# A change to a kernel

A Trainium2 kernel in raw Bass. Each change is traced through the code before it is run; then its result is given, and at the end why.

## The inputs

From the reference program:

~~~python
D_MODEL = 1024
BATCH = 1
SEQ = 512
DEPTH = 2
HEAD_DIM = 64
QBLOCK = 128
N_A = 8
N_B = 8
N_B_KV = 2
WINDOW = 128
N_C = 8
N_IDX = 8
D_IDX = 32
TOPK_MAX = 256
N_D = 8
Q_LORA = 256
KV_LORA = 128
QK_NOPE = 64
QK_ROPE = 32
V_DIM = 64
ROPE_THETA = 10000.0
REL_BUCKETS = 32
REL_MAX_EXACT = 16
REL_MAX_DIST = 128
REL_SLOTS = N_B + N_C
D_FF = 4 * D_MODEL
EPS = 1e-6
EVEN_SIZES = (N_A * HEAD_DIM, N_A * HEAD_DIM, N_A * HEAD_DIM, N_A,
              N_B * HEAD_DIM, N_B_KV * HEAD_DIM, N_B_KV * HEAD_DIM)
EVEN_IN = sum(EVEN_SIZES)
EVEN_OUT = N_A * HEAD_DIM + N_B * HEAD_DIM
ODD_SIZES = (N_C * HEAD_DIM, HEAD_DIM, HEAD_DIM,
             N_IDX * D_IDX, D_IDX, N_IDX,
             Q_LORA, KV_LORA, QK_ROPE)
ODD_IN = sum(ODD_SIZES)
ODD_OUT = N_C * HEAD_DIM + N_D * V_DIM
kernel_name = "hybrid_fox_swa_dsa_mla_trunk"
_drawn_inputs = setup_inputs
def setup_inputs(seed: int = 0) -> dict:
    key = jax.random.key(seed)
    ks = jax.random.split(key, 20)
    NE = (DEPTH + 1) // 2
    NO = DEPTH // 2
    f32 = jnp.float32
    def nrm(k, shape, fan_in):
        return jax.random.normal(k, shape, f32) * (fan_in ** -0.5)
    def gain(k, shape):
        return 1.0 + 0.02 * jax.random.normal(k, shape, f32)
    return {
        "x": jax.random.normal(ks[0], (BATCH, SEQ, D_MODEL), f32),
        "norm_mix_e": gain(ks[1], (NE, D_MODEL)),
        "w_in_e": nrm(ks[2], (NE, D_MODEL, EVEN_IN), D_MODEL),
        "b_forget": 2.0 + 0.5 * jax.random.normal(ks[3], (NE, N_A), f32),
        "sink_logits": 0.5 * jax.random.normal(ks[4], (NE, N_B), f32),
        "w_out_e": nrm(ks[5], (NE, EVEN_OUT, D_MODEL), EVEN_OUT),
        "norm_mix_o": gain(ks[6], (NO, D_MODEL)),
        "w_in_o": nrm(ks[7], (NO, D_MODEL, ODD_IN), D_MODEL),
        "norm_cq": gain(ks[8], (NO, Q_LORA)),
        "norm_ckv": gain(ks[9], (NO, KV_LORA)),
        "w_uq": nrm(ks[10], (NO, Q_LORA, N_D * (QK_NOPE + QK_ROPE)), Q_LORA),
        "w_ukv": nrm(ks[11], (NO, KV_LORA, N_D * (QK_NOPE + V_DIM)), KV_LORA),
        "w_out_o": nrm(ks[12], (NO, ODD_OUT, D_MODEL), ODD_OUT),
        "norm_mlp": gain(ks[13], (DEPTH, D_MODEL)),
        "w_mlp1": nrm(ks[14], (DEPTH, D_MODEL, D_FF), D_MODEL),
        "w_mlp2": nrm(ks[15], (DEPTH, D_FF, D_MODEL), D_FF),
        "rel_bias": 0.5 * jax.random.normal(ks[16], (REL_BUCKETS, REL_SLOTS), f32),
        "norm_final": gain(ks[17], (D_MODEL,)),
    }
def setup_inputs(seed=0):
    import zlib
    import numpy as np
    out = dict(_drawn_inputs(seed))
    spreads = {}
    factors = {'norm_mix_e': 4.436,
     'sink_logits': 8.0,
     'norm_mix_o': 5.97,
     'norm_cq': 8.0,
     'norm_ckv': 8.0,
     'norm_final': 2.868}
    for name, (base, spread) in spreads.items():
        noise = np.random.default_rng([zlib.crc32(name.encode()), seed]).standard_normal(out[name].shape)
        drawn = base * np.exp(spread * noise) if base else spread * noise
        out[name] = __import__('jax').numpy.asarray(drawn.astype(out[name].dtype))
    for name, factor in factors.items():
        out[name] = (out[name] * factor).astype(out[name].dtype)
    return out
~~~

## The kernel

This version passes the check below. Parts that the changes do not touch are left out, as marked.

~~~python
from contextlib import ExitStack
import numpy as np
import concourse.bass as bass
# ... lines 4 to 9 stand in the diff
P = 128
D = 1024
KT = D // P
S = 512
NQ = S // P
DFF = 4 * D
GROUPS = DFF // D
EPS = 1e-6
NEG = -1e30
TAKEN = -3e38
HD = 64
NH = 8
# ... lines 22 to 27 stand in the diff
EVEN_IN, ODD_IN = 2312, 1352
C_LEN, B_LEN = S + P - 1, 2 * W + P - 1
def shape_constants():
    def bucket(n):
        nf = np.float32(max(n, MAX_EXACT)) / np.float32(MAX_EXACT)
        large = MAX_EXACT + int(np.float32(np.log(nf)) / np.float32(np.log(MAX_DIST / MAX_EXACT))
                                * np.float32(BUCKETS - MAX_EXACT))
        return n if n < MAX_EXACT else min(large, BUCKETS - 1)
    onehot = np.zeros((BUCKETS + 1, 1024), np.float32)
# ... lines 37 to 42 left out
    ident = np.eye(P, dtype=np.float32)
    hot = np.zeros((P, NH), np.float32)
    for q in range(4):
        hot[32 * q:32 * q + NH] = np.eye(NH)
    pos = np.arange(S, dtype=np.float32)
    inv = (np.float32(10000.0) ** (-np.arange(0, ROPE, 2, dtype=np.float32) / np.float32(ROPE))).astype(np.float32)
# ... lines 49 to 60 stand in the diff
ADD_BEFORE = {k: sum(NORM_TILES[:i]) - i for i, k in enumerate(NORMS)}
XG_BEFORE = {"mix_e": 0, "mlp0": KT, "mix_o": 2 * KT, "mlp1": 3 * KT, "final": 4 * KT}
def slab_plan():
# ... lines 64 to 69 left out
EVEN, ODD = slab_plan()
# ... lines 71 to 74 left out
N_OUT1 = N_IN1 + len(ODD)
# ... lines 76 to 80 left out
def trunk(nc, x, norm_mix_e, w_in_e, b_forget, sink_logits, w_out_e, norm_mix_o, w_in_o, norm_cq, norm_ckv,
          w_uq, w_ukv, w_out_o, norm_mlp, w_mlp1, w_mlp2, rel_bias, norm_final,
          c_onehot, c_fixed, c_rope, out):
    with ExitStack() as ctx:
        def sb(name, shape, dt=F32):
            return ctx.enter_context(nc.sbuf_tensor(name, shape, dt))
        def sem(name):
            return ctx.enter_context(nc.semaphore(name))
        bank = [ctx.enter_context(nc.psum_tensor(f"bank{i}", [P, 512], F32)) for i in range(8)]
# ... lines 90 to 96 left out
        rstd = sb("rstd", [P, S])
        rstd_q = sb("rstd_q", [P, S])
        rstd_k = sb("rstd_k", [P, S])
        sqsum = sb("sqsum", [P, S])
        sq = sb("sq", [P, 2, S])
        tbuf = sb("tbuf", [P, 2, S])
        probs = sb("probs", [P, 2, 1280])
        probT_h = sb("probT_h", [P, 1280], F32R)
        probT_l = sb("probT_l", [P, 1280], F32R)
        strip_raw = sb("strip_raw", [P, 2, S])
# ... lines 107 to 118 stand in the diff
        bfor = sb("bfor", [NH, 1])
        negmax = sb("negmax", [P, 2, 4])
        expsum = sb("expsum", [P, 2, 4])
        rsum = sb("rsum", [P, 2, 4])
# ... lines 123 to 130 stand in the diff
            at[0] += words
            assert at[0] <= USIZE, at[0]
            return ur[:, at[0] - words:at[0]]
        def tiles(n, w=S):
            return take(n * w).rearrange("p (n w) -> p n w", n=n)
# ... lines 136 to 140 left out
        fl = take(S)
        gb = take(S)
        gf = tiles(2)
        qb = (xh[:, 4:8, :], xl[:, 4:8, :])
        at[0] = 0
        hid = (tiles(KT), tiles(KT))
        at[0] = 0
        wuq = (tiles(2, 1024), tiles(2, 1024))
        wuk = (take(512), take(512))
        wuv = (take(512), take(512))
        cq = (tiles(2), tiles(2))
        ckv = (take(S), take(S))
        qd = (tiles(2), tiles(2))
        kd = (tiles(2), tiles(2))
# ... lines 155 to 166 stand in the diff
        uq_raw = praw[:, 0:1536].rearrange("p (k n) -> p k n", k=2)
        ukv_raw = praw[:, 1536:2560]
        x_tok = praw[:, 0:2048].rearrange("p (a n) -> p a n", a=2)
# ... lines 170 to 172 left out
        g_rows = rstd_q[0:N_GAIN, 0:P]
        table = rstd_q[0:BUCKETS + 1, P:P + 2 * NH]
        w_scaled = rstd_q[0:N_IDX, :]
        kr32 = strip_raw[64:96, 1, :]
        raw_loaded = [sem("raw_loaded0"), sem("raw_loaded1")]
        consts_loaded = sem("consts_loaded")
# ... lines 179 to 187 left out
        w_hi = sem("w_hi")
        w_lo = sem("w_lo")
        slab_done = sem("slab_done")
        slab_taken = sem("slab_taken")
        p_hi = sem("p_hi")
        p_lo = sem("p_lo")
# ... lines 194 to 203 left out
        h_hi = sem("h_hi")
        h_lo = sem("h_lo")
        step_v = sem("step_v")
# ... lines 207 to 213 stand in the diff
        rsum_ready = sem("rsum_ready")
        probs_ready = sem("probs_ready")
        pt_ready = sem("pt_ready")
# ... lines 217 to 228 left out
        wi_scaled = sem("wi_scaled")
# ... lines 230 to 235 left out
        mask_ready = sem("mask_ready")
# ... lines 237 to 242 left out
        dq_taken = sem("dq_taken")
        dq_t = sem("dq_t")
        dq_hi = sem("dq_hi")
        dq_lo = sem("dq_lo")
# ... lines 247 to 257 left out
        class Steps:
# ... lines 259 to 266 left out
            def link(self, ins):
                self.done(ins)
                self.wait()
# ... lines 270 to 286 left out
        def units(j):
            if attention(j) == "B":
                return [(0, 0, 0, 130, 0), (1, 0, 130, 258, 130), (2, 1, 0, 258, 388), (3, 2, 0, 258, 646)]
            return [(0, 0, 0, 128, 0), (2, 0, 128, 384, 128), (1, 1, 0, 256, 512), (3, 2, 0, 512, 768)]
        def unit_of(j, blk):
            return [u for u in units(j) if u[0] == blk][0]
        def attention(j):
            return "ABDC"[j // NH]
# ... lines 295 to 300 left out
        PT_COL = {3: 0, 4: 512, 5: 1024}
# ... lines 302 to 316 left out
        def _(sp):
            def load_slab(n, src=None):
                if n >= 2:
                    sp.wait_ge(w_hi, n - 1)
                    sp.wait_ge(w_lo, n - 1)
                if n == NAR:
                    w = w_in_o[0]
                    dst = raw[:, n % 2, :].rearrange("p (k n) -> p k n", k=KT)
                    for c0, c1, d0 in ((896, 960, 0), (1320, 1352, 64), (1336, 1352, 96), (1320, 1336, 112)):
                        sp.dma_start(dst[:, :, d0:d0 + c1 - c0],
                                     w[:, c0:c1].rearrange("(k p) n -> p k n", p=P)).then_inc(raw_loaded[n % 2], 16)
# ... lines 328 to 331 left out
                sp.dma_start(dst, src).then_inc(raw_loaded[n % 2], 16)
            def load_mlp_group(layer, n0, g):
# ... lines 334 to 336 left out
                for s in range(2 * KT):
                    sp.wait_ge(w_hi, base + (s - 1))
                    sp.wait_ge(w_lo, base + (s - 1))
# ... lines 340 to 346 left out
                    sp.dma_start(dst, src).then_inc(raw_loaded[slot], 16)
            def load_mlp(layer, n0):
                with sp.Fori(0, GROUPS) as g:
                    load_mlp_group(layer, n0, g)
            def load_strip(j):
                slot = j % 2
                if attention(j - 2) in "BC":
                    sp.wait_ge(prep_ready, prep_rank(j - 2) + 1)
                if attention(j) == "B":
                    row, off, width, c0 = j % NH, C_LEN, 2 * W, 2
                else:
                    row, off, width, c0 = NH + j % NH, 0, S, 0
# ... lines 359 to 365 stand in the diff
                             ("mlp1", norm_mlp[1]), ("final", norm_final), ("cq", norm_cq[0]), ("ckv", norm_ckv[0])):
                rows = src.shape[0] // P
                sp.dma_start(g_rows[GAIN[key]:GAIN[key] + rows, :], src.rearrange("(t p) -> t p", p=P))\
                    .then_inc(consts_loaded, 16)
            load_slab(0)
            load_slab(1)
            sp.dma_start(table[0:BUCKETS, :], rel_bias).then_inc(consts_loaded, 16)
            sp.dma_start(onehot, c_onehot).then_inc(consts_loaded, 16)
            sp.dma_start(rope[:, :], c_rope).then_inc(consts_loaded, 16)
            sp.dma_start(bfor[:, :], b_forget.rearrange("a h -> h a")).then_inc(consts_loaded, 16)
            sp.dma_start(sink_in[:, :], sink_logits.to_broadcast([P, NH])).then_inc(consts_loaded, 16)
            for a in range(2, NQ):
                sp.wait_ge(x_turned, 2 * (a - 1))
                sp.dma_start(x_tok[:, a % 2, :], x[0, P * a:P * (a + 1), :]).then_inc(x_loaded[a % 2], 16)
            sp.wait_ge(bias_copied, 1)
            sp.dma_start(bias_rows, bias_out).then_inc(bias_stored, 16)
            for n in range(2, N_OUT0 + 2):
                load_slab(n)
            sp.wait_ge(bias_stored, 16)
            for j in range(NH, 2 * NH):
                load_strip(j)
            sp.wait_ge(pt_ready, pt_before(2 * NH))
            sp.dma_start(uq_raw, w_uq[0].rearrange("(k p) n -> p k n", p=P)).then_inc(low_loaded, 16)
            sp.dma_start(ukv_raw, w_ukv[0]).then_inc(low_loaded, 16)
# ... lines 390 to 394 left out
            sp.wait_ge(kr_ready, 1)
# ... lines 396 to 400 left out
            for a in range(NQ):
                sp.wait_ge(fin_v, a + 1)
                sp.wait_ge(fin_a, a + 1)
                sp.dma_start(out[0, P * a:P * (a + 1), :], otok[:, a % 2, :]).then_inc(out_stored[a % 2], 16)
            for a in range(2):
                sp.wait_ge(out_stored[a], 32)
        @block.tensor
        def _(pe):
            mm = nc.tensor.matmul
# ... lines 410 to 413 left out
            def slab(n, slot, dst, acts, tile_wait=None, width=P):
                pe.wait_ge(w_hi, n + 1)
                pe.wait_ge(w_lo, n + 1)
# ... lines 417 to 423 left out
            def sum_squares(norm):
# ... lines 425 to 429 left out
                mm(bank[0][:, :], ones[:, :], sqsum[:, :], start=True, stop=True).then_inc(sum_ready, 1)
# ... lines 431 to 453 left out
            def scores(j):
# ... lines 455 to 458 left out
                if kind == "D":
                    pe.wait_ge(dq_lo, 2 * (h + 1))
                if j == NH:
                    pe.wait_ge(p_lo, len(EVEN))
                if j == 3 * NH:
                    pe.wait_ge(mask_ready, 1)
                if j == 2 * NH:
                    pe.wait_ge(dv_lo, 4)
                for i, (blk, b, col, width, _) in enumerate(units(j)):
# ... lines 468 to 472 left out
                    if kind == "B":
# ... lines 474 to 476 left out
                        c0 = 0 if width == 258 else 128
# ... lines 478 to 480 left out
                        else:
                            mm(dst[:, 0:2], flip_r[:, :], strip_h[:, slot, 0:2], start=True, stop=False)
                            mm(dst[:, 0:2], flip_r[:, :], strip_l[:, slot, 0:2], start=False, stop=True)
                            mm(dst[:, 2:130], flip_r[:, :], strip_h[:, slot, 130:258], start=True, stop=False)
                            mm(dst[:, 2:130], flip_r[:, :], strip_l[:, slot, 130:258], start=False, stop=False)
# ... lines 486 to 489 left out
                    else:
                        dst = bank[b][:, col:col + width]
                        if kind == "A":
                            t = h // 2
# ... lines 494 to 504 stand in the diff
                            mm(dst, flip_r[:, :], strip_h[:, slot, off:S], start=True, stop=False)
# ... lines 506 to 512 stand in the diff
                        last.then_inc(scores_ready, 1)
            def turn_probs(j):
# ... lines 515 to 517 left out
                if j == 2 * NH:
                    pe.wait_ge(slab_taken, N_OUT1)
                pe.wait_ge(probs_ready, 4 * (j + 1))
                done = None
                parts = pt_parts(j)
                for i, (kt, b, col, q0, nq) in enumerate(parts):
# ... lines 524 to 529 left out
                    for q in range(q0, q0 + nq, P):
                        blk = q // P
                        _, _, _, width, pcol = unit_of(j, blk)
# ... lines 533 to 540 left out
            def values(j):
# ... lines 542 to 544 left out
                for i, (kt, b, col, q0, nq) in enumerate(pt_parts(j)):
                    k = [bb for bb, _ in pt_banks(j)].index(b)
                    pe.wait_ge(pt_lo, pt_before(j) + k + 1)
                    pc = PT_COL[b] + col
# ... lines 549 to 557 left out
            def latent_head(h):
                pe.wait_ge(dq_taken, 2 * h) if h else None
                for k in range(2):
                    last = product(bank[7][:, :], (wuq[0][:, k, P * h:P * (h + 1)], wuq[1][:, k, P * h:P * (h + 1)]),
                                   (cq[0][:, k, :], cq[1][:, k, :]), start=k == 0, stop=k == 1)
                last.then_inc(dq_ready, 1)
                pe.wait_ge(dq_taken, 2 * h + 1)
                product(bank[7][0:64, :], (wuk[0][:, HD * h:HD * (h + 1)], wuk[1][:, HD * h:HD * (h + 1)]),
                        ckv).then_inc(dq_ready, 1)
# ... lines 567 to 585 left out
            pe.wait_ge(consts_loaded, 16 * N_CONST)
            pe.wait_ge(memsets_done, 1)
            for a in range(NQ):
# ... lines 589 to 597 left out
                if a == 1:
                    nc.tensor.transpose(bank[4][:, 0:N_GAIN], g_rows, ident[0:N_GAIN, 0:N_GAIN]).then_inc(gains_turned, 1)
# ... lines 600 to 602 left out
            for n in range(N_OUT0):
# ... lines 604 to 613 left out
                prev = EVEN[n - 1][0] if n else ""
                if prev in ("va0", "va1", "va2", "va3", "vb"):
                    v = [e[0] for e in EVEN if e[0][0] == "v"].index(prev)
# ... lines 617 to 623 stand in the diff
            mlp(N_MLP0, 0, "mlp0")
            for i in range(3):
                n = N_IN1 + i
# ... lines 627 to 630 left out
            pe.wait_ge(wi_scaled, 1)
            for a in range(NQ):
                last = nc.tensor.transpose(bank[3][:, 8 * a:8 * a + 8], w_scaled[:, P * a:P * (a + 1)],
                                           ident[0:8, 0:8])
            last.then_inc(wi_turned, 1)
            pe.wait_ge(p_lo, len(EVEN) + 3)
            for i in range(N_IDX):
                r = 32 * (i % 4)
                for blk in (1, 2, 3):
# ... lines 640 to 643 left out
                    product(bank[blk - 1][:, 0:w], (qi[0][r:r + 32, i // 4, qs], qi[1][r:r + 32, i // 4, qs]),
                            (ki[0][r:r + 32, 0:w], ki[1][r:r + 32, 0:w])).then_inc(idx_ready, 1)
            for i in range(3, len(ODD)):
# ... lines 647 to 652 left out
                if i == 6:
                    pe.wait_ge(relu_ready, 3 * N_IDX)
# ... lines 655 to 665 left out
            pe.wait_ge(p_lo, len(EVEN) + 7)
# ... lines 667 to 694 left out
        def _(act):
            def copy(dst, src, scale=1.0):
                return nc.scalar.activation(dst, src, ACT.Copy, scale=scale)
            def split(slot, loaded, free, width=P):
# ... lines 699 to 701 left out
                copy(wh[:, slot, 0:KT * width], raw[:, slot, 0:KT * width]).then_inc(w_hi, 1)
# ... lines 703 to 717 left out
            def root(norm, dst):
                act.wait_ge(rec_ready, NORMS.index(norm) + 1)
                nc.scalar.activation(dst, sq[:, 1, :], ACT.Sqrt).then_inc(root_ready, 1)
            def normed_hi(norm, m):
                copy(xh[:, m, :], xT[:, m, :], gain[:, GAIN[norm] + m:GAIN[norm] + m + 1]).then_inc(xg_hi, 1)
            def projected(p, name, n):
                t = tbuf[:, n % 2, :]
                if name[0] == "v":
# ... lines 726 to 733 left out
                    else:
                        i = int(name[2])
                        last = copy(va[0][:, :, P * i:P * (i + 1)], b)
                    last.then_inc(p_hi, 1)
# ... lines 738 to 741 left out
                elif name == "kb":
                    for kv in range(2):
                        for d in range(2):
# ... lines 745 to 755 stand in the diff
                    act.wait_ge(vt_ready, 6)
                    b = bank[3][:, :].rearrange("p (a c) -> p a c", a=NQ)
                    for d in range(2):
                        last = copy(vc[0][:, :, HD * d:HD * (d + 1)], b[:, :, HD:P])
                    last.then_inc(p_hi, 1)
                elif name[0:2] == "cq" or name == "ckv":
# ... lines 762 to 765 left out
                    copy(cq[0][:, m, :] if norm == "cq" else ckv[0], t, gain[:, g:g + 1]).then_inc(p_hi, 1)
                else:
                    i = int(name[2])
                    dst = {"ka": ka, "qa": qa, "qb": qb, "qc": qc, "qi": qi}[name[0:2]][0][:, i, :]
                    copy(dst, t).then_inc(p_hi, 1)
            def forget_gate(p):
# ... lines 772 to 777 left out
                copy(fl[0:NH, :], rstd_q[0:NH, :]).then_inc(p_hi, 1)
            def hidden(n, slot, H):
                act.wait_ge(h32, H + 1)
                copy(hid[0][:, slot, :], sq[:, slot % 2, :]).then_inc(h_hi, 1)
            def mlp_group(n0, H0, g, norm=None):
                for s in range(2 * KT):
# ... lines 784 to 789 left out
                    elif norm:
                        m = s - KT
                        square(norm, m, xT[:, m, :], (slab_taken, n + 1))
                        if norm == "final":
                            copy(xT[:, m, :], xT[:, m, :], gain[:, GAIN[norm] + m:GAIN[norm] + m + 1]).then_inc(xg_hi, 1)
# ... lines 795 to 801 left out
            def strip(j):
# ... lines 803 to 809 left out
                copy(strip_h[:, slot, 0:width], strip_raw[:, slot, 0:width]).then_inc(strip_hi_ready, 1)
            def heads(first, last):
                for s in head_steps(first, last):
                    if first <= s + 3 < last and attention(s + 3) in "BC":
                        strip(s + 3)
                    if s >= first:
                        for k, (b, w) in enumerate(pt_banks(s)):
# ... lines 817 to 819 left out
                            copy(probT_h[:, PT_COL[b]:PT_COL[b] + w], bank[b][:, 0:w]).then_inc(pt_hi, 1)
                    if first <= s + 2 < last:
# ... lines 822 to 825 left out
                        us = units(j)
# ... lines 827 to 833 left out
                    if s >= first:
                        tile, r = out_tile(s)
                        act.wait_ge(o_ready, s + 1)
                        copy(xh[r:r + HD, tile, :], bank[6][r:r + HD, :]).then_inc(o_hi, 1)
                    if first <= s + 3 < last and attention(s + 3) == "D":
                        h, slot = (s + 3) % NH, (s + 3) % 2
                        act.wait_ge(dq_t, h + 1)
                        copy(qd[0][0:96, slot, :], tbuf[0:96, 0, :]).then_inc(dq_hi, 1)
                        act.wait_ge(dq_taken, 2 * h + 2)
                        copy(kd[0][0:HD, slot, :], tbuf[0:HD, 1, :]).then_inc(dq_hi, 1)
# ... lines 844 to 848 left out
                    square(norm, m, xT[:, m, :], (slab_taken, n + 1))
                for m in range(KT):
                    normed_hi(norm, m)
# ... lines 852 to 860 stand in the diff
                    copy(xT[:, 4 * half:4 * half + 4, P * a:P * (a + 1)],
                         bank[2 * (a % 2) + half][:, :].rearrange("p (k c) -> p k c", k=4)).then_inc(x_copied, 1)
            act.wait_ge(gains_turned, 1)
            copy(gain[:, :], bank[4][:, 0:N_GAIN]).then_inc(setup_act, 1)
            act.wait_ge(bias_made, 1)
            for c in range(2):
                last = copy(bias_out[:, 512 * c:512 * (c + 1)], bank[5 + c][0:2 * NH, :])
# ... lines 868 to 904 left out
            copy(wuv[0].rearrange("p (h c) -> p h c", c=HD), kv3[:, :, HD:P]).then_inc(low_hi, 1)
# ... lines 906 to 908 left out
            for i in range(N_IDX):
                for blk in (1, 2, 3):
                    c0, w = SC[blk]
# ... lines 912 to 916 left out
                    nc.scalar.activation(relu[:, c0:c0 + w], bank[blk - 1][:, 0:w], ACT.Relu,
                                         scale=float(D_IDX ** -0.5)).then_inc(relu_ready, 1)
# ... lines 919 to 943 left out
            for a in range(NQ):
# ... lines 945 to 947 left out
                copy(otok[:, a % 2, 512:1024], bank[(2 * a + 1) % 6][:, :], fin[:, 3, a:a + 1]).then_inc(fin_a, 1)
        @block.gpsimd
        def _(pool):
            def sub(dst, a, b):
                return nc.gpsimd.tensor_tensor(dst, a, b, ALU.subtract)
            def split(slot, n, width=P):
                pool.wait_ge(w_hi, n + 1)
                c = slice(0, KT * width)
                sub(wl[:, slot, c], raw[:, slot, c], wh[:, slot, c].bitcast(F32)).then_inc(w_lo, 1)
            def mlp(n0):
                with pool.Fori(0, GROUPS) as g:
                    for s in range(2 * KT):
                        split((n0 + s) % 2, 16 * g + (n0 + s))
            def prepare(j):
# ... lines 962 to 968 stand in the diff
                        .then_inc(prep_ready, 1)
                elif attention(j) in "BC":
                    width = S
                    if attention(j) == "B":
# ... lines 973 to 977 left out
                    sub(strip_l[:, slot, 0:width], strip_raw[:, slot, 0:width],
                        strip_h[:, slot, 0:width].bitcast(F32)).then_inc(prep_ready, 1)
            def heads(first, last):
# ... lines 981 to 993 stand in the diff
            for n in range(N_OUT0 + 2, N_MLP0):
                split(n % 2, n)
            mlp(N_MLP0)
# ... lines 997 to 1010 left out
            pool.wait_ge(idx_added, 3 * N_IDX)
            for blk in (1, 2, 3):
                c0 = SC[blk][0] + P * blk
# ... lines 1014 to 1023 left out
        def _(dve):
            v = nc.vector
            own = Steps(dve, step_v)
            def f(ap):
                return ap.bitcast(F32)
            def sub(dst, a, b):
                return v.tensor_tensor(dst, a, f(b), ALU.subtract)
# ... lines 1031 to 1041 left out
            def take_slab(n, scale=1.0):
                dve.wait_ge(slab_done, n + 1)
                rank = n if n < N_OUT0 else len(EVEN) + n - N_IN1
                if rank >= 3:
                    dve.wait_ge(p_lo, rank - 1)
                v.scalar_tensor_tensor(tbuf[:, n % 2, :], pj(n)[:, :], scale, rstd[:, :], ALU.mult, ALU.mult)\
                    .then_inc(slab_taken, 1)
            def add_squares(norm, m):
# ... lines 1050 to 1052 left out
                v.tensor_tensor(sqsum[:, :], sqsum[:, :], sq[:, m % 2, :], ALU.add).then_inc(sq_added, 1)
            def normed_lo(norm, m):
                T = XG_BEFORE[norm] + m
                dve.wait_ge(xg_hi, T + 1)
                v.scalar_tensor_tensor(xl[:, m, :], xT[:, m, :], gain[:, GAIN[norm] + m:GAIN[norm] + m + 1],
                                       f(xh[:, m, :]), ALU.mult, ALU.subtract).then_inc(xg_lo, 1)
            def projected(p, name, n):
                t = tbuf[:, n % 2, :]
                dve.wait_ge(p_hi, p + 1)
# ... lines 1062 to 1070 stand in the diff
                        hi, lo = (vb[a][:, kv, :].rearrange("p (a c) -> p a c", a=NQ) for a in range(2))
                        for d in range(2):
                            c = slice(HD * d, HD * (d + 1))
                            last = sub(lo[:, :, c], b[:, :, HD * kv:HD * (kv + 1)], hi[:, :, c])
                elif name[0:2] == "va":
                    i = int(name[2])
                    c = slice(P * i, P * (i + 1))
                    last = sub(va[1][:, :, c], bank[1 + i % 2][:, :].rearrange("p (a c) -> p a c", a=NQ), va[0][:, :, c])
# ... lines 1079 to 1105 left out
                last.then_inc(p_lo, 1)
            def forget_gate():
# ... lines 1108 to 1110 left out
                v.tensor_scalar(t0, t0, bfor[:, :], None, ALU.add).then_inc(slab_taken, 1)
                dve.wait_ge(slab_taken, 1)
                v.scalar_tensor_tensor(s0, t0, -1.0, t0, ALU.mult, ALU.min).then_inc(fg_in, 1)
# ... lines 1114 to 1123 left out
                v.tensor_tensor_scan(q0, s0, t0, 0.0, ALU.mult, ALU.add).then_inc(fg_in, 1)
                dve.wait_ge(fg_in, 3)
            def mlp_group(n0, H0, g, norm=None):
                for s in range(2 * KT):
# ... lines 1128 to 1130 left out
                    if s < KT:
                        H = 8 * g + (H0 + s)
                        t, h = tbuf[:, s % 2, :], sq[:, s % 2, :]
                        v.tensor_tensor(t, ps, rstd[:, :], ALU.mult).then_inc(slab_taken, 1)
# ... lines 1135 to 1137 left out
                        v.scalar_tensor_tensor(h, t, 0.0, t, ALU.max, ALU.mult).then_inc(h32, 1)
                        dve.wait_ge(h_hi, H + 1)
                        sub(hid[1][:, s, :], h, hid[0][:, s, :]).then_inc(h_lo, 1)
                    else:
                        m = s - KT
                        v.tensor_tensor(xT[:, m, :], ps, xT[:, m, :], ALU.add).then_inc(slab_taken, 1)
# ... lines 1144 to 1153 left out
            def out_projection(n0, norm):
                for m in range(KT):
                    dve.wait_ge(slab_done, n0 + m + 1)
                    v.tensor_tensor(xT[:, m, :], pj(n0 + m)[:, :], xT[:, m, :], ALU.add).then_inc(slab_taken, 1)
# ... lines 1158 to 1161 left out
            def heads(first, last):
                for s in head_steps(first, last):
                    if s >= first:
                        for k, (b, w) in enumerate(pt_banks(s)):
                            dve.wait_ge(pt_hi, pt_before(s) + k + 1)
                            c = slice(PT_COL[b], PT_COL[b] + w)
                            sub(probT_l[:, c], bank[b][:, 0:w], probT_h[:, c]).then_inc(pt_lo, 1)
                    if first <= s + 2 < last:
# ... lines 1170 to 1172 left out
                        us = units(j)
                        for i, (blk, b, col, w, _) in enumerate(us):
                            dve.wait_ge(scores_ready, 3 * j + b + 1)
                            m = v.reduce_max(negmax[:, j % 2, blk:blk + 1], bank[b][:, col:col + w], AX.X, negate=True)
                            if i + 1 == len(us) or us[i + 1][1] != b:
                                m.then_inc(max_ready, 1)
                    if s >= first:
                        tile, r = out_tile(s)
                        dve.wait_ge(o_hi, s + 1)
                        sub(xl[r:r + HD, tile, :], bank[6][r:r + HD, :], xh[r:r + HD, tile, :]).then_inc(o_lo, 1)
                    if first <= s + 2 < last:
                        j = s + 2
                        dve.wait_ge(exp_done, 3 * (j + 1))
# ... lines 1186 to 1211 stand in the diff
                own.link(v.tensor_tensor(b, t[96:128, :], rope[96:128, :], ALU.mult))
                return v.tensor_tensor(dst, a, b, ALU.add)
            v.memset(sinks[:, :, :], NEG)
            v.memset(table[BUCKETS:BUCKETS + 1, :], NEG)
            v.memset(ones[:, :], 1.0)
            v.memset(fl[0:64, :].bitcast(F32), 0.0)
            v.memset(fl[64:128, :].bitcast(F32), 1.0)
            v.memset(gb[0:64, :].bitcast(F32), 1.0)
            v.memset(gb[64:128, :].bitcast(F32), 0.0).then_inc(memsets_done, 1)
# ... lines 1221 to 1245 left out
            rotate(tbuf[:, N_IN1 % 2, :], kr32).then_inc(kr_rotated, 1)
# ... lines 1247 to 1251 left out
            v.tensor_copy(widx[:, :, :].rearrange("p a b -> p (a b)"), bank[3][:, 0:NQ * N_IDX]).then_inc(widx_ready, 1)
            dve.wait_ge(widx_ready, 1)
            dve.wait_ge(low_lo, 1)
            for i in range(N_IDX):
                for blk in (1, 2, 3):
                    c0, w = SC[blk]
                    dve.wait_ge(relu_ready, 3 * i + blk)
                    wcol = widx[:, blk, i:i + 1]
                    if i == 0:
                        e = v.tensor_scalar(score[:, c0:c0 + w], relu[:, c0:c0 + w], wcol, None, ALU.mult)
                    else:
                        dve.wait_ge(idx_added, 3 * (i - 1) + blk)
                        e = v.scalar_tensor_tensor(score[:, c0:c0 + w], relu[:, c0:c0 + w], wcol, score[:, c0:c0 + w],
                                                   ALU.mult, ALU.add)
                    e.then_inc(idx_added, 1)
            dve.wait_ge(kr_hi, 1)
            for slot in range(2):
# ... lines 1269 to 1283 stand in the diff
                    take_slab(n)
                if 3 < i <= 7:
                    projected(p0 + i - 1, ODD[i - 1][0], n - 1)
                if i == 7:
# ... lines 1288 to 1297 stand in the diff
                if n > N_OUT1 - 4:
                    projected(p0 + n - 1 - N_IN1, ODD[n - 1 - N_IN1][0], n - 1)
            projected(p0 + len(ODD) - 1, "qc3", N_OUT1 - 1)
            dve.wait_ge(p_lo, len(EVEN) + len(ODD))
            for t in range(5):
                if t < 4:
                    dve.wait_ge(dv_ready, t + 1)
                    v.tensor_tensor(tbuf[:, t % 2, :], bank[1 + t % 2][:, :], rstd_k[:, :], ALU.mult).then_inc(dv_taken, 1)
# ... lines 1306 to 1320 left out
            v.scalar_tensor_tensor(fin[:, 3, :], fin[:, 1, :], 1.5, y, ALU.add, ALU.mult).then_inc(fin_ready, 1)
# ... lines 1322 to 1344 left out
~~~

## The check

Each version is built for the chip and then run in the instruction-level simulator with its race detector on. The run must end, and the outputs must be finite and agree with the reference within bounds. A version can fail by a data race, a semaphore race, a deadlock, NaN or inf, wrong values, a read of memory that it has not written, or a refusal by the build. The simulator fills memory that was never written with NaN and refuses most reads of bytes that still belong to an earlier tile.

## Change 1, to the kernel above

~~~diff
--- before.py
+++ after.py
@@ -4,6 +4,7 @@
 from concourse import mybir
 F32 = mybir.dt.float32
 F32R = mybir.dt.float32r
+BF16 = mybir.dt.bfloat16
 ALU = mybir.AluOpType
 ACT = mybir.ActivationFunctionType
 AX = mybir.AxisListType
@@ -22,6 +23,8 @@
 W = 128
 N_IDX, D_IDX = 8, 32
 TOPK = min(256, S // 4)
+ROUNDS = TOPK // 8
+EARLY_ROUNDS = 12
 ROPE = 32
 Q_LORA, KV_LORA = 256, 128
 BUCKETS, MAX_EXACT, MAX_DIST = 32, 16, 128
@@ -49,12 +52,13 @@
     ang = inv[:, None] * pos[None, :]
     cos, sin = np.cos(ang).astype(np.float32), np.sin(ang).astype(np.float32)
     rope = np.zeros((P, S), np.float32)
+    rope[0:64] = 1
     rope[64:96] = np.concatenate([cos, cos])
     rope[96:128] = np.concatenate([-sin, sin])
     causal = np.where(np.arange(P)[None, :] <= np.arange(P)[:, None], 0, NEG).astype(np.float32)
-    fixed = np.concatenate([ident, ident[::-1], causal, hot], axis=1)
+    fixed = np.concatenate([ident, hot, ident[::-1], causal], axis=1)
     return {"c_onehot": onehot, "c_fixed": np.ascontiguousarray(fixed), "c_rope": rope}
-N_CONST = 13
+N_CONST = 14
 NORMS = ("mix_e", "mlp0", "mix_o", "cq", "ckv", "mlp1", "final")
 NORM_TILES = (KT, KT, KT, 2, 1, KT, KT)
 SQ_BEFORE = {k: sum(NORM_TILES[:i]) for i, k in enumerate(NORMS)}
@@ -107,12 +111,12 @@
         strip_h = sb("strip_h", [P, 2, S], F32R)
         strip_l = sb("strip_l", [P, 2, S], F32R)
         rope = sb("rope", [P, S])
-        ident_r = sb("ident_r", [P, P], F32R)
+        ident_b = sb("ident_b", [P, P], BF16)
         flip_r = sb("flip_r", [P, P], F32R)
         ones = sb("ones", [P, P])
-        fixed = sb("fixed", [P, 3 * P + NH])
+        fixed = sb("fixed", [P, P + NH])
         ident = fixed[:, 0:P]
-        hot = fixed[:, 3 * P:3 * P + NH]
+        hot = fixed[:, P:P + NH]
         gain = sb("gain", [P, N_GAIN])
         sinks = sb("sinks", [P, NH, 2])
         sink_in = sb("sink_in", [P, NH])
@@ -123,8 +127,10 @@
         widx = sb("widx", [P, NQ, N_IDX])
         best8 = sb("best8", [P, 3, 8])
         fin = sb("fin", [P, 4, NQ])
-        causal = sb("causal", [P, P], F32R)
-        USIZE = 20608
+        causal = sb("causal", [P, P], BF16)
+        score = sb("score", [P, 1152])
+        mask_c = sb("mask_c", [P, 1152], BF16)
+        USIZE = 19456
         ur = sb("ur", [P, USIZE], F32R)
         at = [0]
         def take(words):
@@ -155,12 +161,10 @@
         vd = (tiles(NQ), tiles(NQ))
         kc = (take(S), take(S))
         vc = (tiles(NQ, P), tiles(NQ, P))
-        mask_c = take(1152)
         qc = (xh[:, 0:4, :], xl[:, 0:4, :])
         qi = (qd[0], qd[1])
         ki = (kd[0][:, 0, :], kd[1][:, 0, :])
         kr = (kd[0][64:96, :, :], kd[1][64:96, :, :])
-        score = probs[:, 0, 0:1152]
         relu = probs[:, 1, 0:1152]
         SC = {1: (0, 256), 2: (256, 384), 3: (640, 512)}
         praw = probs[:, :, :].rearrange("p a b -> p (a b)")
@@ -207,7 +211,6 @@
         step_a = sem("step_a")
         fg_in = sem("fg_in")
         fg_out = sem("fg_out")
-        fg_rows = sem("fg_rows")
         scores_ready = sem("scores_ready")
         max_ready = sem("max_ready")
         exp_done = sem("exp_done")
@@ -359,7 +362,8 @@
                 src = bias_rows[row:row + 1, off:off + width + P - 1]
                 src = bass.AP(src.tensor, src.offset, [[1, P], [1, width]])
                 sp.dma_start(strip_raw[:, slot, c0:c0 + width], src).then_inc(strip_loaded[slot], 16)
-            sp.dma_start(fixed[:, :], c_fixed).then_inc(consts_loaded, 16)
+            sp.dma_start(fixed[:, :], c_fixed[:, 0:P + NH]).then_inc(consts_loaded, 16)
+            sp.dma_start(rstd_k[:, 0:2 * P], c_fixed[:, P + NH:3 * P + NH]).then_inc(consts_loaded, 16)
             for a in range(2):
                 sp.dma_start(x_tok[:, a, :], x[0, P * a:P * (a + 1), :]).then_inc(x_loaded[a], 16)
             for key, src in (("mix_e", norm_mix_e[0]), ("mlp0", norm_mlp[0]), ("mix_o", norm_mix_o[0]),
@@ -494,11 +498,11 @@
                             mm(dst, fl[:, qs], gf[:, slot, 0:width], start=True, stop=False)
                             product(dst, (qa[0][r:r + 64, t, qs], qa[1][r:r + 64, t, qs]),
                                     (ka[0][r:r + 64, t, 0:width], ka[1][r:r + 64, t, 0:width]), start=False, stop=False)
-                            last = mm(dst[:, P * blk:P * (blk + 1)], ident_r[:, :], causal[:, :], start=False, stop=True)
+                            last = mm(dst[:, P * blk:P * (blk + 1)], ident_b[:, :], causal[:, :], start=False, stop=True)
                         elif kind == "D":
                             product(dst, (qd[0][0:96, slot, qs], qd[1][0:96, slot, qs]),
                                     (kd[0][0:96, slot, 0:width], kd[1][0:96, slot, 0:width]), start=True, stop=False)
-                            last = mm(dst[:, P * blk:P * (blk + 1)], ident_r[:, :], causal[:, :], start=False, stop=True)
+                            last = mm(dst[:, P * blk:P * (blk + 1)], ident_b[:, :], causal[:, :], start=False, stop=True)
                         else:
                             t = h // 2
                             off = S - width
@@ -506,7 +510,7 @@
                             mm(dst, flip_r[:, :], strip_l[:, slot, off:S], start=False, stop=False)
                             if blk:
                                 c0, w = SC[blk]
-                                mm(dst, ident_r[:, :], mask_c[:, c0:c0 + w], start=False, stop=False)
+                                mm(dst, ident_b[:, :], mask_c[:, c0:c0 + w], start=False, stop=False)
                             last = product(dst, (qc[0][r:r + 64, t, qs], qc[1][r:r + 64, t, qs]),
                                            (kc[0][r:r + 64, 0:width], kc[1][r:r + 64, 0:width]), start=False)
                     if last_in_bank:
@@ -617,7 +621,7 @@
                     if v >= 2:
                         pe.wait_ge(p_lo, n - 2)
                     turn_values(n - 1, 1 + v % 2)
-            pe.wait_ge(fg_rows, 1)
+            pe.wait_ge(p_lo, 1)
             pe.wait_ge(p_lo, len(EVEN) - 4)
             heads(0, 16)
             out_projection(N_OUT0, 0, 16)
@@ -745,11 +749,10 @@
                             last = copy(kb[0][HD * d:HD * (d + 1), kv, :], t[HD * kv:HD * (kv + 1), :])
                     last.then_inc(p_hi, 1)
                 elif name == "nar":
+                    copy(w_scaled, t[32:32 + N_IDX, :], float(N_IDX ** -0.5)).then_inc(wi_scaled, 1)
                     for r in range(0, P, 32):
-                        copy(ki[0][r:r + 32, :], t[0:32, :])
-                    copy(w_scaled, t[32:32 + N_IDX, :], float(N_IDX ** -0.5)).then_inc(wi_scaled, 1)
-                    act.wait_ge(wi_scaled, 1)
-                    copy(best8[0:1, 0, 0:1], t[0:1, 0:1]).then_inc(p_hi, 1)
+                        last = copy(ki[0][r:r + 32, :], t[0:32, :])
+                    last.then_inc(p_hi, 1)
                 elif name == "kv":
                     for d in range(2):
                         copy(kc[0][HD * d:HD * (d + 1), :], t[0:HD, :])
@@ -852,9 +855,9 @@
             act.wait_ge(consts_loaded, 16 * N_CONST)
             act.wait_ge(memsets_done, 1)
             copy(sinks[:, :, 0], sink_in[:, :])
-            copy(ident_r[:, :], ident)
-            copy(flip_r[:, :], fixed[:, P:2 * P])
-            copy(causal[:, :], fixed[:, 2 * P:3 * P])
+            copy(ident_b[:, :], ident)
+            copy(flip_r[:, :], rstd_k[:, 0:P])
+            copy(causal[:, :], rstd_k[:, P:2 * P])
             for a in range(2):
                 for half in range(2):
                     act.wait_ge(x_turned, 2 * a + half + 1)
@@ -962,7 +965,7 @@
                 slot, h = j % 2, j % NH
                 if attention(j) == "A":
                     if j == 0:
-                        pool.wait_ge(fg_rows, 1)
+                        pool.wait_ge(p_lo, 1)
                     if j >= 2:
                         pool.wait_ge(scores_ready, 3 * (j - 1))
                     nc.gpsimd.tensor_scalar(gf[:, slot, :], gb.bitcast(F32), hot[:, h:h + 1], None, ALU.mult)\
@@ -981,13 +984,17 @@
                 for s in head_steps(first, last):
                     if first <= s + 3 < last:
                         prepare(s + 3)
-                    if first <= s + 2 < last:
-                        j = s + 2
-                        pool.wait_ge(rsum_ready, j + 1)
-                        for blk, _, _, w, pc in units(j):
-                            p = probs[:, j % 2, pc:pc + w]
-                            nc.gpsimd.tensor_scalar(p, p, rsum[:, j % 2, blk:blk + 1], None, ALU.mult)\
-                                .then_inc(probs_ready, 1)
+                    if first <= s + 3 < last and attention(s + 3) == "D":
+                        latent_head(s + 3)
+            def latent_head(j):
+                h, slot = j % NH, j % 2
+                pool.wait_ge(dq_taken, 2 * h + 1)
+                nc.gpsimd.tensor_tensor(tbuf[64:96, 0, :], tbuf[64:96, 0, :], sq[64:96, 0, :], ALU.add).then_inc(dq_t, 1)
+                pool.wait_ge(dq_hi, 2 * h + 1)
+                pool.wait_ge(dq_t, h + 1)
+                sub(qd[1][0:96, slot, :], tbuf[0:96, 0, :], qd[0][0:96, slot, :].bitcast(F32)).then_inc(dq_lo, 1)
+                pool.wait_ge(dq_hi, 2 * h + 2)
+                sub(kd[1][0:HD, slot, :], tbuf[0:HD, 1, :], kd[0][0:HD, slot, :].bitcast(F32)).then_inc(dq_lo, 1)
             for n in range(N_OUT0 + 2):
                 split(n % 2, n, NH if n == 0 else P)
             heads(0, 2 * NH)
@@ -1062,9 +1069,7 @@
                 if name == "fa":
                     own.link(sub(fl[32:32 + NH, :], rstd_q[0:NH, :], fl[0:NH, :]))
                     v.tensor_scalar(gb[64:64 + NH, :], f(fl[0:NH, :]), -1.0, None, ALU.mult)
-                    v.tensor_scalar(gb[96:96 + NH, :], f(fl[32:32 + NH, :]), -1.0, None, ALU.mult).then_inc(fg_rows, 1)
-                    dve.wait_ge(fg_rows, 1)
-                    last = v.memset(best8[:, 0, :], 0.0)
+                    last = v.tensor_scalar(gb[96:96 + NH, :], f(fl[32:32 + NH, :]), -1.0, None, ALU.mult)
                 elif name == "vb":
                     b = bank[1][:, :].rearrange("p (a c) -> p a c", a=NQ)
                     for kv in range(2):
@@ -1186,26 +1191,37 @@
                         if j >= 2:
                             dve.wait_ge(probs_ready, 4 * (j - 1))
                         v.reciprocal(rsum[:, j % 2, :], expsum[:, j % 2, :]).then_inc(rsum_ready, 1)
+                        dve.wait_ge(rsum_ready, j + 1)
+                        for blk, _, _, w, pc in us:
+                            pr = probs[:, j % 2, pc:pc + w]
+                            v.tensor_scalar(pr, pr, rsum[:, j % 2, blk:blk + 1], None, ALU.mult).then_inc(probs_ready, 1)
                     if first <= s + 3 < last and attention(s + 3) == "D":
                         latent_head(s + 3)
+                    if first == 2 * NH and 0 <= s - first < ROUNDS - EARLY_ROUNDS:
+                        top8()
+                    if first == 2 * NH and s - first == ROUNDS - EARLY_ROUNDS:
+                        v.tensor_scalar(mask_c[:, :], score[:, :], 0.5 * TAKEN, NEG, ALU.is_gt, ALU.mult)\
+                            .then_inc(mask_ready, 1)
             def latent_head(j):
                 h, slot = j % NH, j % 2
-                t = tbuf[:, 0, :]
+                scale = float((HD + ROPE) ** -0.5)
                 if h:
                     dve.wait_ge(dq_lo, 2 * h)
                 dve.wait_ge(dq_ready, 2 * h + 1)
-                v.scalar_tensor_tensor(t, bank[7][:, :], float((HD + ROPE) ** -0.5), rstd_q[:, :], ALU.mult, ALU.mult)\
-                    .then_inc(dq_taken, 1)
-                dve.wait_ge(dq_taken, 2 * h + 1)
-                rotate(t, t[64:96, :]).then_inc(dq_t, 1)
+                v.scalar_tensor_tensor(tbuf[0:96, 0, :], bank[7][0:96, :], scale, rstd_q[0:96, :], ALU.mult, ALU.mult)
+                v.scalar_tensor_tensor(sq[64:96, 0, :], bank[7][96:128, :], scale, rstd_q[96:128, :],
+                                       ALU.mult, ALU.mult).then_inc(dq_taken, 1)
                 dve.wait_ge(dq_ready, 2 * h + 2)
                 v.tensor_tensor(tbuf[0:HD, 1, :], bank[7][0:HD, :], rstd_k[0:HD, :], ALU.mult).then_inc(dq_taken, 1)
-                dve.wait_ge(dq_taken, 2 * h + 2)
-                dve.wait_ge(dq_t, h + 1)
-                dve.wait_ge(dq_hi, 2 * h + 1)
-                sub(qd[1][0:96, slot, :], tbuf[0:96, 0, :], qd[0][0:96, slot, :]).then_inc(dq_lo, 1)
-                dve.wait_ge(dq_hi, 2 * h + 2)
-                sub(kd[1][0:HD, slot, :], tbuf[0:HD, 1, :], kd[0][0:HD, slot, :]).then_inc(dq_lo, 1)
+            def top8():
+                for blk in (1, 2, 3):
+                    c0, w = SC[blk]
+                    last = v.max(best8[:, blk - 1, :], score[:, c0:c0 + w])
+                own.link(last)
+                for blk in (1, 2, 3):
+                    c0, w = SC[blk]
+                    last = v.match_replace(score[:, c0:c0 + w], best8[:, blk - 1, :], score[:, c0:c0 + w], TAKEN)
+                own.link(last)
             def rotate(t, dst):
                 a, b = sq[64:96, 0, :], sq[64:96, 1, :]
                 v.tensor_tensor(a, t[64:96, :], rope[64:96, :], ALU.mult)
@@ -1269,15 +1285,6 @@
                 last = sub(kr[1][:, slot, :], kr32, kr[0][:, slot, :])
             last.then_inc(kr_ready, 1)
             dve.wait_ge(causal_cut, 1)
-            def top8(r):
-                for blk in (1, 2, 3):
-                    c0, w = SC[blk]
-                    last = v.max(best8[:, blk - 1, :], score[:, c0:c0 + w])
-                own.link(last)
-                for blk in (1, 2, 3):
-                    c0, w = SC[blk]
-                    last = v.match_replace(score[:, c0:c0 + w], best8[:, blk - 1, :], score[:, c0:c0 + w], TAKEN)
-                own.link(last)
             for i in range(3, len(ODD)):
                 n = N_IN1 + i
                 if i < 7:
@@ -1288,10 +1295,10 @@
                     rsqrt("cq", rstd_q[:, :])
                 if i == 9:
                     rsqrt("ckv", rstd_k[:, :])
-                for r in range(2):
-                    top8(2 * (i - 3) + r)
-            assert TOPK == 8 * 2 * (len(ODD) - 3)
-            v.tensor_scalar(mask_c, score, 0.5 * TAKEN, NEG, ALU.is_gt, ALU.mult).then_inc(mask_ready, 1)
+                for _ in range(min(2, EARLY_ROUNDS - 2 * (i - 3))):
+                    top8()
+                if i == 9:
+                    own.link(v.tensor_tensor(rstd_q[:, :], rstd_q[:, :], rope[:, :], ALU.mult))
             dve.wait_ge(slab_done, N_OUT1)
             for n in range(N_OUT1 - 4, N_OUT1):
                 take_slab(n, HD ** -0.5)
~~~

### Trace

1. Hunks in diff order.
- `BF16`, `ROUNDS` = 128 // 8 = 16 and `EARLY_ROUNDS` = 12 are added.
- `rope[0:64] = 1`; `fixed` is reordered to ident, hot, flip, causal; `N_CONST` goes from 13 to 14.
- `ident_r` becomes bf16 `ident_b`; `fixed` shrinks to [128, 136]; `causal` and `mask_c` become bf16; `score` gets its own tensor; `USIZE` falls by 1152.
- `fg_rows` is removed; PE and GpSimd wait on `p_lo` >= 1 instead.
- SP loads flip and causal into `rstd_k[:, 0:256]`; ACT setup copies read them there.
- The mask matmuls take `ident_b`.
- ACT "nar" is reordered, with `p_hi` on the last `ki` copy.
- The `probs` scaling moves from GpSimd to DVE. The rotation add and the `qd[1]`, `kd[1]` subtractions move to GpSimd (`dq_taken`, `dq_t`, `dq_hi`, `dq_lo`, `tbuf`, `sq`).
- DVE "fa" puts `p_lo` on the last `gb` write.
- Four `top8` rounds and the `mask_c` write move into the D heads.
- `rstd_q` is multiplied by `rope` at i == 9.

2. Constants and space. Printed `consts_loaded` DMAs: 2 for `c_fixed`, 7 gains, then table, onehot, rope, bfor and sink. That is 14, matching `N_CONST`. `c_fixed` columns are ident 0:128, hot 128:136, flip 136:264 and causal 264:392. The second DMA reads 136:392, so flip lands in `rstd_k[:, 0:128]` and causal in 128:256, as ACT reads them after `consts_loaded`. Space per partition: `score` +4608, `mask_c` +2304, `ur` -4608, `fixed` -1024, `ident_b` -256, `causal` -256. The net is +768 bytes; the total cannot be formed. `rstd_k` is next written for the "ckv" norm, by ACT's `root` and then by DVE's `rsqrt("ckv")`, behind semaphores that later ACT instructions raise.

3. The bf16 matmuls. Both operands are bf16 and the output is fp32 PSUM, which is legal. The values 1.0 and 0 are exact, and -1e30 stays finite and hugely negative in bf16. The `start` flags are unchanged, so accumulation is as before.

4. Forget rows. Does `p_lo` >= 1 cover both `gb` writes and `fl[32:40]`? The `fl` subtraction is linked by `own.link`. `p_lo` sits on the second `gb` write, behind the first on DVE, whose queue the Trainium skill page "PSUM — Partial Sum Buffer" gives as strict FIFO. `load_slab` splits slab 0 at width `NH`, so "fa" is projection 0 and owns the first increment. The dropped `best8` memset is not needed, since `v.max` writes `best8` before `match_replace` reads it. "nar" still gives one `wi_scaled` and one `p_hi`, and `p_hi` sits on the last ACT read of `t`.

5. Probability scaling. DVE waits `rsum_ready` >= j + 1 before using `rsum` as a pointer scalar, which closes the same-engine read. `exp_done` >= 3(j + 1) covers ACT's write of `probs`. Four increments per j keep `probs_ready` at 4(j + 1): j = 16 gives 68 and j = 31 gives 128. `us` is set in the earlier block under the same condition.

6. Round count. For i = 3..8, `min(2, 12 - 2(i-3))` is 2 (12, 10, 8, 6, 4, 2), giving 12 rounds. At i = 9 it is 0, and it is negative afterwards. In heads with first = 16, s = 16..19 add 4 rounds, and s = 20 writes `mask_c`. The total is 16. PE needs `mask_ready` at j = 24, near s = 22, and DVE's step 20 needs scores only up to j = 22, so no cycle forms. `score` no longer aliases `probs`, so the D heads cannot overwrite it. The last `own.link` orders `match_replace` before the mask read.

7. Rotation values. Old: rows 64:96 = t[64:96]·cos + t[96:128]·(∓sin), with t = bank·scale·rstd. New: `rstd_q` carries 1, cos and ∓sin by row, DVE forms both products, and GpSimd adds them. The result is the same. The second product reads PSUM and SBUF from partition 96 and writes from 64, with one SBUF input only. GpSimd operands are all SBUF, and both inputs start on the same partition. `rsqrt("cq")` at i == 8 precedes the multiply at i == 9, with linked rounds between. The call at i == 7 is left out.

8. GpSimd `latent_head`, reads of data, for h = 0, 3, 7.
- The add waits `dq_taken` >= 1, 7, 15. That increment sits on DVE's second product, behind the `tbuf[0:96, 0]` write.
- ACT copies `qd[0]` after `dq_t` >= h + 1.
- The first `sub` waits `dq_hi` >= 1, 7, 15 and its own `dq_t`. This meets the cross-core warning of the Trainium skill page "GPSIMD Engine Reference".
- The second `sub` waits `dq_hi` >= 2, 8, 16. ACT raises that only after `dq_taken` >= 2h + 2, so `tbuf[0:64, 1]` is written by then.
- DVE rewrites `tbuf` and `sq` for head h after `dq_lo` >= 2h, when both GpSimd subtractions and both ACT copies of head h - 1 are done.

9. Waits lost in the move: who keeps GpSimd from overwriting `qd[1][0:96, slot]` while PE still reads head j - 2 of that slot? Take j = 19 at s = 16, slot 1; the reader is `scores(17)`. The chain is: `sub` waits `dq_taken` >= 7, raised by DVE in step 16, after DVE waited `scores_ready` for j = s + 2 = 18 in that step. Matmuls finish in program order, so `scores(17)` is complete. At j = 23 the same holds through `scores_ready` for 22. For j = 16 and 17 the earlier readers are the indexer products on `qi` and `ki`, which DVE has passed through `relu_ready` >= 24. `kd[1][0:64]` does not touch `kr` rows 64:96.

10. Does DVE reuse `tbuf` or `sq` after head 7 while GpSimd still reads them? The removed DVE waits on `dq_hi` no longer cover this. The next printed DVE writes follow `out_projection`, behind `slab_done`. PE raises that after `scores(23)`, which waited `dq_lo` >= 16, so the order holds through PE. For h = 0 there is no `dq_lo` wait. The `dv` loop writes `tbuf` before it, and the t = 4 trip and the `dv_lo` lines are left out. The old first write was at the same place. The new `sq[64:96, 0]` write replaces the old `rotate` write but loses the `dq_taken` self-wait in front of it; earlier readers of `sq` finished by the end of `rsqrt("ckv")`.

11. Deadlock. The chain PE `dq_ready`, DVE `dq_taken`, GpSimd `dq_t`, ACT `dq_hi`, GpSimd `dq_lo`, PE scores runs in each engine's step order. GpSimd no longer waits on `rsum_ready`, so it runs ahead; `prepare` for "A" holds on `scores_ready` >= 3(j - 1) before reusing the `gf` slot. The matching waits for B and C strips are left out. A `strip_l` overwrite there would need its own guard. At s + 3 = j the old code had passed `rsum_ready` only for j - 2, which implied `scores(j - 2)` complete, and that implicit order is now gone. `strip_l` reads `strip_h`, so `prepare` must wait on ACT's `strip_hi_ready`. ACT issues `strip(j)` after the exp of j - 2 in the previous step, which waited on maxima and hence on `scores(j - 2)`.

12. Weighing. The counts, values and operand rules close on printed lines. The riskiest access is the GpSimd write of `strip_l` and `qd[1]` after the loss of the `rsum_ready` wait. `pool.wait_ge(dq_taken, 2 * h + 1)` closes `qd[1]`, and the ACT chain closes `strip_l`, partly on lines left out. A race there or a space refusal stays possible but is not shown. The forecast is a pass.

Verdict before the run: it passes the check (chance of passing: 66 in 100).

### Result

The version failed with a data race.

~~~text
RaceCondition: Serialization hazard (Pool instruction with Q7 core 4 reading SBUF partitions 64-79 then Pool instruction with Q7 core 0 reading SBUF partitions 64-79): the earlier instruction is Pool instruction #144 and engine Pool is only synchronized with Pool instructions through #142 when the current instruction issues; two Q7 cores both reading, or both writing, the same 16 SBUF partitions at the same time can corrupt data and hang the Pool engine (seen on trn2 hardware). Make the Pool engine wait for the earlier instruction's completion before it issues the current one.
Earlier instruction:
I-7636 :  PL TensorTensor wait:S[w_hi]>=104 out=[dt.float32r@wl_set+1024:[[2048, 128], [1, 1024]]] in=[dt.float32@raw_set+1024:[[2048, 128], [1, 1024]], dt.float32@wh_set+1024:[[2048, 128], [1, 1024]]] op=AluOpType.subtract  update:S[w_lo]++1
Current instruction:
I-7638 :  PL TensorTensor wait:S[dq_taken]>=1 out=[dt.float32@tbuf_set+65536:[[1024, 32], [1, 512]]] in=[dt.float32@tbuf_set+65536:[[1024, 32], [1, 512]], dt.float32@sq_set+65536:[[1024, 32], [1, 512]]] op=AluOpType.add  update:S[dq_t]++1
~~~

## Trying a fix

The message sets two Pool instructions against each other. Earlier, I-7636 (#144) is the `sub` of `split` over 128 partitions; its `w_hi` >= 104 means n = 103, likely `N_OUT1 + 1`. Its core 4 reads partitions 64-79. Current, I-7638 is the new add of `latent_head` for h = 0. It starts at partition 64, so core 0 reads 64-79. Its wait, `dq_taken` >= 1, proves Pool only through #142, likely slab 101, PE's last need before the heads. The change set this off by moving the add to `nc.gpsimd`. Pool must wait for its own `w_lo` >= 104 before the first add. For h > 0, DVE's `dq_lo` >= 2h wait precedes `dq_taken`, and inside a head `dq_t` orders add before `sub`. One wait at h = 0 therefore suffices.

~~~diff
--- before.py
+++ after.py
@@ -989,4 +989,6 @@
             def latent_head(j):
                 h, slot = j % NH, j % 2
+                if h == 0:
+                    pool.wait_ge(w_lo, N_OUT1 + 2)
                 pool.wait_ge(dq_taken, 2 * h + 1)
                 nc.gpsimd.tensor_tensor(tbuf[64:96, 0, :], tbuf[64:96, 0, :], sq[64:96, 0, :], ALU.add).then_inc(dq_t, 1)
~~~

`w_lo` rises once per split, so 104 needs splits 0 to 103 complete, #144 included. All stand before the add in Pool's order and none depends on the heads, so the wait cannot deadlock; later `w_lo` increments follow it on Pool. The count rests on left-out slab constants, but n = 103 fits. The D and C heads had not been checked past this add, so a hidden race or wrong value is the remaining risk. A pass is likely. Chance of passing: 83 in 100.

The patched version passed the check.

The pass confirms that the order on `w_lo` closes the reported hazard and that no further fault shows in the D and C heads; the patched version was not run on a chip. The patch cures the fault. It gives up only the overlap of the first add with the Pool instructions just before it, #143 and #144. The count 104 leans on left-out slab constants, as the forecast said. The printed code shows no other place to mend.

## Why change 1 failed

The deciding rule comes from the message: two Q7 cores must not both read, or both write, the same 16 partitions at once, even in different tensors. The Trainium skill page "GPSIMD Engine Reference" says that a core starts its next instruction without waiting for the others. Before the change the add ran on DVE, in `rotate`, so no such pair arose. On trn2 the overlap has been seen to corrupt data and hang the engine; whether the cores meet depends on timing.

The trace in hindsight. No step looked at the GpSimd instruction before the new add. Step 8 said "The add waits `dq_taken` >= 1, 7, 15" and applied the cross-core warning only to the following `sub`: "This meets the cross-core warning". It assumed that only shared data needs a wait between GpSimd instructions. Step 7 passed the operands with "both inputs start on the same partition", not noting that this is the only printed GpSimd instruction starting at partition 64.

For h = 0 the sole wait in the failing version's `latent_head` before the add, `pool.wait_ge(dq_taken, 2 * h + 1)`, names no GpSimd completion; by the message it covers Pool only through #142. That `split` is the actual predecessor stands in left-out lines.

Step 7 also misplaced a call: the printed `if i == 7:` stands directly before the diff's line `rsqrt("cq", rstd_q[:, :])`, so that call runs at i == 7, not at i == 8, and it is not left out. It still precedes the multiply at i == 9. Step 4 credited `load_slab` with the width `NH`, but the printed line that uses it is GpSimd's `split(n % 2, n, NH if n == 0 else P)`. Neither slip bears on the fault.

The counts of steps 2, 5 and 6 recount correctly. Step 12 ranked `strip_l` and `qd[1]` as riskiest; the patched version keeps those writes unchanged and no race was reported there.

To carry over. The Q7 cores of a GpSimd compute instruction are counted from the start partition of the operand. When a change adds such an instruction, compare its start partitions with those of the earlier ones. Where different cores would both read, or both write, the same 16 partitions, or one would read what the other wrote, check that GpSimd waits for the earlier instruction's completion. For two reads or two writes this holds even on unrelated tensors, and it holds as well for an instruction starting at partition 0 after one starting at 64. Check the first trip separately, where the predecessor lies outside the loop.
